# A change to a kernel

A Trainium2 kernel in raw Bass. Each change is traced through the code before it is run; then its result is given, and at the end why.

## The inputs

From the reference program:

~~~python
D_MODEL = 1024
BATCH = 1
SEQ = 256
DEPTH = 2
D_MIX = D_MODEL
POOL_WIDTH = D_MIX // 4
POOL_WINDOWS = (2, 4, 8, 16)
POOL_GROUP = POOL_WIDTH // len(POOL_WINDOWS)
QK_NOPE = 128
QK_ROPE = 64
V_HEAD = 128
ATTN_WIDTH = D_MIX - POOL_WIDTH
N_HEADS = ATTN_WIDTH // V_HEAD
Q_LORA = 384
KV_LORA = 256
IN_WIDTH = POOL_WIDTH + Q_LORA + KV_LORA + QK_ROPE
ROPE_THETA = 10000.0
Q_BLOCK = 128
N_EXPERTS = 64
TOP_K = 8
N_GROUPS = 8
TOPK_GROUPS = 4
D_EXPERT = D_MODEL // 4
ROUTED_SCALE = 2.5
DISPATCH_BLOCK = 256
DEEPNORM_ALPHA = (2.0 * DEPTH) ** 0.25
DEEPNORM_BETA = (8.0 * DEPTH) ** -0.25
LN_EPS = 1e-5
RMS_EPS = 1e-6
kernel_name = "hybrid_pool_mla_moe_deepnorm_adaln"
_drawn_inputs = setup_inputs
def setup_inputs(seed: int = 0) -> dict:
    key = jax.random.key(seed)
    ks = jax.random.split(key, 26)
    L, D, E, F = DEPTH, D_MODEL, N_EXPERTS, D_EXPERT
    def nrm(k, shape, scale):
        return jax.random.normal(k, shape, jnp.float32) * scale
    return {
        "x": nrm(ks[0], (BATCH, SEQ, D), 1.0),
        "c": nrm(ks[1], (BATCH, D), 1.0),
        "positions": (jnp.arange(SEQ, dtype=jnp.int32)[None, :]
                      + jax.random.randint(ks[2], (BATCH, 1), 0, 4096, dtype=jnp.int32)),
        "w_ada": nrm(ks[3], (L, D, 6 * D), D ** -0.5),
        "b_ada": nrm(ks[4], (L, 6 * D), 0.01),
        "w_in": nrm(ks[5], (L, D, IN_WIDTH), D ** -0.5),
        "q_norm_g": 1.0 + nrm(ks[6], (L, Q_LORA), 0.01),
        "kv_norm_g": 1.0 + nrm(ks[7], (L, KV_LORA), 0.01),
        "w_uq": nrm(ks[8], (L, Q_LORA, N_HEADS * (QK_NOPE + QK_ROPE)), Q_LORA ** -0.5),
        "w_ukv": nrm(ks[9], (L, KV_LORA, N_HEADS * (QK_NOPE + V_HEAD)), KV_LORA ** -0.5),
        "w_pool": nrm(ks[10], (L, len(POOL_WINDOWS), POOL_GROUP, POOL_GROUP), POOL_GROUP ** -0.5),
        "pool_scale": 1.0 + nrm(ks[11], (L, POOL_WIDTH), 0.1),
        "w_out": nrm(ks[12], (L, D_MIX, D), DEEPNORM_BETA * D_MIX ** -0.5),
        "ln1_g": 1.0 + nrm(ks[13], (L, D), 0.01),
        "ln1_b": nrm(ks[14], (L, D), 0.01),
        "w_router": nrm(ks[15], (L, D, E), D ** -0.5),
        "router_bias": nrm(ks[16], (L, E), 0.01),
        "w_exp_gate": nrm(ks[17], (L, E, D, F), D ** -0.5),
        "w_exp_up": nrm(ks[18], (L, E, D, F), D ** -0.5),
        "w_exp_down": nrm(ks[19], (L, E, F, D), DEEPNORM_BETA * F ** -0.5),
        "w_sh_gate": nrm(ks[20], (L, D, F), D ** -0.5),
        "w_sh_up": nrm(ks[21], (L, D, F), D ** -0.5),
        "w_sh_down": nrm(ks[22], (L, F, D), DEEPNORM_BETA * F ** -0.5),
        "ln2_g": 1.0 + nrm(ks[23], (L, D), 0.01),
        "ln2_b": nrm(ks[24], (L, D), 0.01),
    }
def setup_inputs(seed=0):
    import zlib
    import numpy as np
    out = dict(_drawn_inputs(seed))
    spreads = {}
    factors = {'q_norm_g': 7.072, 'kv_norm_g': 4.11}
    for name, (base, spread) in spreads.items():
        noise = np.random.default_rng([zlib.crc32(name.encode()), seed]).standard_normal(out[name].shape)
        drawn = base * np.exp(spread * noise) if base else spread * noise
        out[name] = __import__('jax').numpy.asarray(drawn.astype(out[name].dtype))
    for name, factor in factors.items():
        out[name] = (out[name] * factor).astype(out[name].dtype)
    return out
~~~

## The kernel

This version passes the check below. Parts that the changes do not touch are left out, as marked.

~~~python
from contextlib import ExitStack
import numpy as np
import concourse.bass as bass
from concourse import mybir
P = 128
F32 = mybir.dt.float32
F32R = mybir.dt.float32r
I32 = mybir.dt.int32
ALU = mybir.AluOpType
ACT = mybir.ActivationFunctionType
AX_X = mybir.AxisListType.X
NT = 2
T = NT * P
D = 1024
KT = D // P
# ... lines 16 to 19 left out
QL, KVL, ROPE, NOPE, VH = 384, 256, 64, 128, 128
# ... lines 21 to 30 left out
RING = 4
# ... lines 32 to 39 left out
ALPHA = (2.0 * L) ** 0.25
LN_EPS, RMS_EPS = 1e-5, 1e-6
ROUTED = 2.5
SCALE = float(QW) ** -0.5
# ... lines 44 to 50 stand in the diff
WIN_ORDER = (5, 6, 7, 0, 1, 2, 3, 4)
TWO_PI_PARTS = (6.28125, 0.0019350051879882812, 3.0199159819567396e-07)
MAGIC = 12582912.0
SLOT_W = 3 * KT * F
# ... lines 55 to 60 left out
C_ONE = C_UP + P
# ... lines 62 to 112 left out
def decoder_trunk(nc, x, c, positions, w_ada, b_ada, w_in, q_norm_g, kv_norm_g, w_uq, w_ukv, w_pool,
# ... lines 114 to 117 left out
    with ExitStack() as ctx:
# ... lines 119 to 123 left out
        ring = sb("ring", RING * SLOT_W)
        w1_at = -(-nc.sbuf_base // 32) * 32
        w1 = sb("w1", 2 * NT * D + SLOT_W)
# ... lines 127 to 133 left out
        flex = sb("flex", SLOT_W)
# ... lines 135 to 137 left out
        modl = sb("modl", 2 * KT)
# ... lines 139 to 142 left out
        acc0 = sb("acc0", ADA_W)
# ... lines 144 to 151 left out
        win3 = w1[:, 0:KT * INW].rearrange("p (k n) -> p k n", k=KT)
        wout3 = w1[:, 0:KT * D].rearrange("p (k n) -> p k n", k=KT)
        uq3 = w2[:, 0:3 * H * QW].rearrange("p (k n) -> p k n", k=3)
        ukv3 = ring[:, ADA_BUFS * ADA_W:ADA_BUFS * ADA_W + 2 * H * 256].rearrange("p (k n) -> p k n", k=2)
# ... lines 156 to 160 left out
        ones = const[:, C_ONE:C_ONE + P]
        freq = const[:, C_FREQ:C_FREQ + HALF]
        one_of_32 = const[:, C_SEL:C_SEL + 1]
        one_of_4 = const[:, C_SEL4:C_SEL4 + 4]
        g2_col, b2_col = colk[:, 0:KT], colk[:, KT:2 * KT]
        slot_at = [(ring, k * SLOT_W) for k in range(RING)] + [(flex, 0), (w1, 2 * NT * D)]
# ... lines 167 to 171 left out
        def up_w(s):
            return part_w(s, KT * F, KT * F).rearrange("p (k f) -> p k f", k=KT)
        def down_w(s):
            return part_w(s, 2 * KT * F, KT * F).rearrange("p (k d) -> p k d", k=FT)
# ... lines 176 to 183 stand in the diff
        mod_bias = [None, sc_row[:, 0:512], sh_row[:, 0:512]]
        mod_val = [None, sc_row[:, 512:1024], sh_row[:, 512:1024]]
        at = [2 * SLOT_W]
        def carve(n):
            at[0] += n
            return ring[:, at[0] - n:at[0]]
# ... lines 190 to 217 left out
        S = scat[:, T + 2 * D:].rearrange("p (j n) -> p j n", j=NT)
# ... lines 219 to 245 left out
        G = rt(256).rearrange("p (j e) -> p j e", j=NT)
# ... lines 247 to 285 left out
        ps = ctx.enter_context(nc.psum_tensor("ps", [P, 8, 512], F32))
        acc3 = ps[:, 0:4, :].rearrange("p (j h) n -> p j h n", j=NT)
        MOD_BANK = (None, 6, 7)
        LAT_BANK = (4, 5, 7)
# ... lines 290 to 307 stand in the diff
        p0_landed = [sem(f"p0_landed{i}") for i in range(CHUNKS * 2)]
        win_landed = [sem(f"win_landed{i}") for i in range(CHUNKS)]
        gu_landed = [[sem(f"gu_landed{half}_{i}") for i in range(SLOTS // 2)] for half in range(2)]
        down_landed = [sem(f"down_landed{i}") for i in range(SLOTS // 2)]
        def passed(eng):
            eng.sem_inc(s["waits_passed"], 1)
        def btab_value(eng, r):
            return eng.value_load(btab[0:1, ds(r, 1)], min_val=B0, max_val=MAXB)
        def blocks(eng, r):
            begin = btab_value(eng, r)
            return begin, btab_value(eng, r + 1)
        def placed(eng, place):
            return eng.value_load(otab[0:1, ds(place, 1)], min_val=0, max_val=E - 1)
        block = ctx.enter_context(nc.Block())
        def start_counts(eng, counts="", twice="", ones=()):
            for n in counts.split():
                eng.sem_inc(s[n], B0)
            for n in twice.split():
                eng.sem_inc(s[n], 2 * B0)
            for one in ones:
                eng.sem_inc(one, 1)
        @block.sync
        def _(sp):
# ... lines 331 to 334 left out
            def ada_tiles(l, part, kts):
                for kt in kts:
                    n = ADA_JOBS[l][part] + kt
# ... lines 338 to 343 stand in the diff
                    sp.dma_start(mod_bias[part][32 * g:32 * g + 32, :],
                                 src[:, g * 512:(g + 1) * 512].to_broadcast([32, 512])).then_inc(s[f"bias{part}_in"], 16)
            def store_mod(l, part):
                sp.wait_ge(s["mod_val_ready"], l * 2 + part)
                dst = mod_dram[ds(l, 1), part * ADA_W:(part + 1) * ADA_W].rearrange("a (g n) -> (a g) n", g=4)
                sp.dma_start(dst, mod_val[part][0:P:32, :]).then_inc(s["mod_written"], 16)
                sp.wait_ge(s["mod_written"], (l * 2 + part) * 16)
            def lay(w, l):
                return w[ds(l, 1)]
            def load_gate_up(l, half, slots, experts):
                dst, w = ((gate_w, w_exp_gate), (up_w, w_exp_up))[half]
                for slot, e in zip(slots, experts):
                    src = w[ds(l, 1), ds(e, 1)].rearrange("a b (p k) f -> p (a b k) f", k=KT)
                    sp.dma_start(dst(slot), src).then_inc(gu_landed[half][slot // 2], 16)
# ... lines 358 to 360 left out
            def row(dst, src, sm_):
                sp.dma_start(dst, src.to_broadcast([P, D])).then_inc(sm_, 16)
            def load_w_in(l, first, end, piece):
                src = lay(w_in, l).rearrange("a (k p) n -> p (a k) n", p=P)
                sp.dma_start(win3[:, first:end, :], src[:, first:end, :]).then_inc(win_landed[piece], 16)
            def vectors(l):
                sp.dma_start(colv[:, 0:3], lay(q_norm_g, l).rearrange("a (k p) -> p (a k)", p=P)).then_inc(s["vec_in"], 16)
# ... lines 368 to 381 left out
            for l in range(L):
                def mod_row(dst, m, sm_):
                    row(dst, mod_dram[ds(l, 1), m * D:(m + 1) * D], sm_)
                if l == 0:
                    for ck in range(CHUNKS):
                        if ck == CHUNKS - 1:
                            load_w_in(0, 2 * ck, 2 * ck + 2, ck)
                        for half in range(2):
                            kts = slice(half * KT // 2, (half + 1) * KT // 2)
                            for h in range(2):
                                first = h * D + ck * CHUNK_W // 2
                                src = w_ada[0:1, :, first:first + CHUNK_W // 2].rearrange("a (k p) n -> p (a k) n", p=P)
                                sp.dma_start(p0_chunk(ck)[:, kts, h, :], src[:, kts, :]).then_inc(p0_landed[2 * ck + half], 16)
                        if ck < CHUNKS - 1:
                            load_w_in(0, 2 * ck, 2 * ck + 2, ck)
                    sp.dma_start(band_sb, band_dram).then_inc(s["band_in"], 16)
# ... lines 398 to 400 left out
                    sp.wait_ge(s["p0_done"], 3)
                    load_ukv(0)
                    ada_tiles(0, 1, (0, 1, 2, 3))
                    ada_bias(0, 1)
# ... lines 405 to 422 stand in the diff
                    load_w_in(1, 0, 3, 0)
                    load_w_in(1, 3, 5, 1)
                    sp.wait_ge(s["layer_ready"], 1)
                    ada_bias(1, 1)
                    ada_bias(1, 2)
                    vectors(1)
# ... lines 429 to 435 stand in the diff
                if l:
                    sp.wait_ge(s["x2_ready"], NT)
                def load_w_out(first, end):
                    src = lay(w_out, l).rearrange("a (k p) n -> p (a k) n", p=P)
                    sp.dma_start(wout3[:, first:end, :], src[:, first:end, :]).then_inc(s["wout_in"], 16)
                sp.dma_start(router3, lay(w_router, l).rearrange("a (p k) e -> p (a k) e", k=KT)).then_inc(s["router_in"], 16)
                row(lng_row, lay(ln1_g, l), s["rows1_in"])
                row(lnb_row, lay(ln1_b, l), s["rows1_in"])
# ... lines 444 to 448 left out
                sp.wait_ge(s["jobs_done"], (l + 1) * 12)
# ... lines 450 to 452 left out
                load_down(l, (1,), (1,))
                ada_tiles(l, 2, (6, 7))
                sp.wait_ge(s["scores_done"], (l + 1) * H)
# ... lines 456 to 461 stand in the diff
                for dst, src in ((g1_col, lay(ln1_g, l)), (b1_col, lay(ln1_b, l)),
                                 (sc2_col, mod_dram[ds(l, 1), 4 * D:5 * D]), (sh2_col, mod_dram[ds(l, 1), 3 * D:4 * D])):
                    sp.dma_start(dst, src.rearrange("a (p k) -> p (a k)", k=KT)).then_inc(s["cols_in"], 16)
                sp.dma_start(rbias, lay(router_bias, l).to_broadcast([P, E])).then_inc(s["rbias_in"], 16)
# ... lines 466 to 475 stand in the diff
                sp.wait_ge(s["x1_ready"], l + 1)
                mod_row(g_row, 5, s["rows2_in"])
                row(lng_row, lay(ln2_g, l), s["rows2_in"])
                row(lnb_row, lay(ln2_b, l), s["rows2_in"])
                sp.wait_ge(s["sh_up_done"], l + 1)
# ... lines 481 to 483 left out
                sp.wait_ge(s["sh_free"], l + 2)
                passed(sp)
                load_down(l, (3,), (3,))
                sp.wait_ge(s["table_ready"], l + 2)
                passed(sp)
                def refill(l, q, used_round, place):
# ... lines 490 to 492 left out
                    sp.wait_ge(s["gate_done"], used)
                    passed(sp)
                    load_gate_up(l, 0, slots, experts)
                    sp.wait_ge(s["gu_done"], used)
# ... lines 497 to 518 left out
        def _(pe):
            mm = nc.tensor.matmul
# ... lines 521 to 527 left out
            def keep_busy(bank, n, width=512):
                for _ in range(n):
                    mm(ps[:, bank, 0:width], ident, steady[:, 0:width], start=True, stop=True)
# ... lines 531 to 546 left out
            for l in range(L):
                if l == 0:
# ... lines 549 to 560 left out
                    def turn_chunk(c):
                        pe.wait_ge(s["p0_done"], c + 1)
                        for i in range(2):
                            for h in range(2):
                                at_col = c * CHUNK_W + h * CHUNK_W // 2 + i * P
                                last = mm(ps[:, 7, h * KT + 2 * c + i:h * KT + 2 * c + i + 1], acc0[:, at_col:at_col + P],
                                          ones[:, 0:1], start=True, stop=True)
                        last.then_inc(s["p0_columns"], 1)
                    keep_busy(6, 4)
                    turn_chunk(0)
                    for c in range(CHUNKS):
                        pe.wait_ge(win_landed[c], 16)
                        for i in range(2):
                            kt = 2 * c + i
                            pe.wait_ge(s["xT_ready"], kt + 1)
                            project_in(kt, 0, kt == 0, kt == KT - 1)
                            if i and c + 1 < CHUNKS:
# ... lines 578 to 581 left out
                else:
                    def turn_x2(j):
                        pe.wait_ge(s["n2_ready"], j + 1)
                        if j:
                            pe.wait_ge(s["xT_ready"], 2 * KT)
                        tv = t3[:, j, :].rearrange("p (k q) -> p k q", k=KT)
                        for upper_half in (1, 0):
# ... lines 589 to 605 stand in the diff
                                pe.wait_ge(win_landed[(3, 0, 1)[i // 3]], 32)
                            pe.wait_ge(s["xT_ready"], (j + 1) * KT + i + 1)
                            project_in(kt, j, i == 0, i == KT - 1)
                            if j == 0 and i == 5:
                                turn_x2(1)
                pe.wait_ge(s["projA_ready"], l + 1)
                pe.wait_ge(s["projD_ready"], l + 1)
                pe.wait_ge(s["band_in"], (l + 1) * 16)
                for g in range(2):
                    for i in range(2):
                        o = ps[i * 64:(i + 1) * 64, 1, :]
                        u = 2 * g + i
                        mm(o[:, g * T:(g + 1) * T], proj3[:, 0, u * 64:(u + 1) * 64], band0[:, u, :], start=True, stop=False)
                        last = mm(o[:, g * T + P:(g + 1) * T], proj3[:, 1, u * 64:(u + 1) * 64], band1[:, u, :], start=False, stop=True)
                last.then_inc(s["tm_done"], 1)
                for j in range(NT):
                    pe.wait_ge(s["lat_ready"], l * NT + j + 1)
                    for i in range(5):
                        last = tr(ps[:, LAT_BANK[i // 2], (i % 2) * T + j * P:(i % 2) * T + (j + 1) * P],
                                  proj3[:, j, POOL + i * P:POOL + (i + 1) * P], ident)
                        if j == NT - 1 and i in (1, 3, 4):
                            last.then_inc(s["lat_done"], 1)
                pe.wait_ge(s["krp_ready"], l + 1)
# ... lines 629 to 715 left out
                for h in range(H):
# ... lines 717 to 720 left out
                    pe.wait_ge(s["PT_ready"], l * H + h + 1)
                    v = [v3[:, j, h * VH:(h + 1) * VH] for j in range(NT)]
                    mm(ps[:, h, 0:P], v[0], PT[:, h % 2, 0:P], start=True, stop=True)
                    mm(ps[:, h, P:2 * P], v[0], PT[:, h % 2, P:2 * P], start=True, stop=False)
                    mm(ps[:, h, P:2 * P], v[1], PT[:, h % 2, 2 * P:3 * P], start=False, stop=True).then_inc(s["pv_done"], 1)
                pe.wait_ge(s["wout_in"], (l + 1) * 32)
                pe.wait_ge(s["pv_ready"], (l + 1) * H)
                def mix(j, half):
                    for kt in range(KT):
                        last = mm(acc3[:, j, half, :], xT3[:, kt, j * P:(j + 1) * P],
                                  wout3[:, kt, half * 512:(half + 1) * 512], start=kt == 0, stop=kt == KT - 1)
                    last.then_inc(s["mix_done"], 1)
                def turn_normed(j):
                    pe.wait_ge(s["t_ready"], l * NT + j + 1)
                    tv = t3[:, j, :].rearrange("p (q k) -> p k q", k=KT)
                    for kt in range(KT):
                        tr(ps[:, 4 + kt // 2, (kt % 2) * T + j * P:(kt % 2) * T + (j + 1) * P],
                           tv[:, kt, :], ident).then_inc(s["h2T_done"], 1)
                mix(0, 0)
                mix(0, 1)
                pe.wait_ge(s["mod_val_ready"], (l + 1) * 2)
# ... lines 742 to 748 stand in the diff
                        last = mm(ps[:, bank, f * T:(f + 1) * T], w[:, kt, f * P:(f + 1) * P], xT3[:, kt, :],
                                  start=kt == 0, stop=kt == KT - 1)
                    return last
                pe.wait_ge(s["h2A_ready"], (l + 1) * KT)
                pe.wait_ge(s["router_in"], (l + 1) * 16)
                pe.wait_ge(s["sh_landed"], (l + 1) * 48)
                for kt in range(KT):
                    pe.wait_ge(s["h2D_ready"], l * KT + kt + 1)
                    for j in range(NT):
                        last = mm(ps[:, j, 0:E], xT3[:, kt, j * P:(j + 1) * P], router3[:, kt, :],
                                  start=kt == 0, stop=kt == KT - 1)
                    if kt == KT - 1:
                        last.then_inc(s["logits_done"], 1)
                    shared(gate_w(3), 2, 0, (kt,))
                shared(gate_w(3), 2, 1).then_inc(s["sh_gate_done"], 1)
                shared(up_w(3), 3, 0)
                for j in range(NT):
                    for half in range(2):
# ... lines 767 to 769 left out
                        last.then_inc(s["back_done"], 1)
                pe.wait_ge(s["sel_ready"], l + 1)
# ... lines 772 to 897 left out
        def _(act):
# ... lines 899 to 911 left out
            for l in range(L):
                if l == 0:
                    table_for(ACT.Sqrt)
                    for kt in range(KT):
                        act.wait_ge(s["xT_done"], kt // 2 + 1)
                        act.wait_ge(s["modl_ready"], kt // 2 + 1)
                        fn(xT3[:, kt, :], ps[:, 4 + kt // 2 % 2, (kt % 2) * T:(kt % 2 + 1) * T], ACT.Identity,
                           scale=modl[:, KT + kt:KT + kt + 1], bias=modl[:, kt:kt + 1]).then_inc(s["xT_ready"], 1)
                else:
                    table_for(ACT.Sqrt)
                    for j in range(NT):
# ... lines 923 to 925 left out
                        for i, kt in enumerate(WIN_ORDER):
                            if i in (0, 3):
                                act.wait_ge(s["xT_done"], CHUNKS + 2 * j + (1 if i == 0 else 2))
                            fn(xT3[:, kt, j * P:(j + 1) * P], ps[:, X2_BANK[j][kt // 4], (kt % 4) * P:(kt % 4 + 1) * P], ACT.Identity,
                               scale=modl[:, KT + kt:KT + kt + 1], bias=modl[:, kt:kt + 1]).then_inc(s["xT_ready"], 1)
# ... lines 931 to 946 left out
                for k in range(5):
                    act.wait_ge(s["lat_done"], l * 3 + k // 2 + 1)
                    fn(latT3[:, k, :], ps[:, LAT_BANK[k // 2], (k % 2) * T:(k % 2 + 1) * T], ACT.Copy,
                       scale=colv[:, k:k + 1]).then_inc(s["latT_ready"], 1)
                act.wait_ge(s["krT_done"], l + 1)
                fn(krT3, ps[:, 0, :].rearrange("p (v t) -> p v t", v=2), ACT.Copy).then_inc(s["krT_ready"], 1)
                for n in range(2, 12):
                    act.wait_ge(s["jobs_done"], l * 12 + n + 1)
                    b = ps[:, JOB_BANK[n % 5], :]
                    if n < 5:
                        dst, src = qT3[:, 2 * (n - 2):2 * (n - 2) + 2, :], b.rearrange("p (h t) -> p h t", h=2)
                    elif n < 8:
                        dst, src = kT3[:, 2 * (n - 5):2 * (n - 5) + 2, :], b.rearrange("p (h t) -> p h t", h=2)
                    else:
                        j, hh = divmod(n - 8, 2)
                        dst, src = v3[:, j, hh * 3 * VH:(hh + 1) * 3 * VH], b[:, 0:3 * VH]
# ... lines 963 to 990 left out
                for kt in range(KT):
                    act.wait_ge(s["h2T_done"], l * NT * KT + (kt | 1) + 1)
                    fn(xT3[:, kt, 0:P], ps[:, 4 + kt // 2, (kt % 2) * T:(kt % 2) * T + P], ACT.Identity,
                       scale=gain_col[:, kt:kt + 1], bias=offset_col[:, kt:kt + 1]).then_inc(s["h2A_ready"], 1)
# ... lines 995 to 1035 left out
                for j in range(NT):
# ... lines 1037 to 1039 left out
                    fn(G_sb, t3[:, j, :], ACT.Identity, scale=-1.0 / D, accum_out=nmu[:, j:j + 1]).then_inc(s["nmu2_ready"], 1)
                    act.wait_ge(s["nmu2_ready"], n)
                    fn(G_sb, t3[:, j, :], ACT.Square, bias=nmu[:, j:j + 1], accum_out=ssd[:, j:j + 1]).then_inc(s["var2_ready"], 1)
                    act.wait_ge(s["var2_ready"], n)
                    fn(std[:, j:j + 1], ssd[:, j:j + 1], ACT.Sqrt, scale=1.0 / D, bias=eps_ln).then_inc(s["std2_ready"], 1)
        @block.gpsimd
        def _(pool):
            eng = nc.gpsimd
            start_counts(pool, "S_ready rc_ready dist_ready")
            eng.memset(acc0[:, :], 0.0).then_inc(s["acc0_zeroed"], 1)
            eng.memset(eps_ln, LN_EPS)
            eng.memset(eps_rms, RMS_EPS).then_inc(s["eps_set"], 1)
            pool.wait_ge(s["consts_in"], 16)
            eng.tensor_copy(idg[:, 8:8 + P], ident).then_inc(s["ident_ready"], 1)
            for l in range(L):
                def one_hot(count, n):
                    shape = [P, NT, n, P // n]
                    iota = const[:, C_IOTA:C_IOTA + P // n].unsqueeze(1).unsqueeze(1).to_broadcast(shape)
                    eng.tensor_tensor(S.rearrange("p j (g n) -> p j g n", g=n), iota,
                                      Rc[:, :, 0:n].unsqueeze(3).to_broadcast(shape), ALU.subtract).then_inc(s["dist_ready"], 1)
                    pool.wait_ge(s["dist_ready"], count)
                    passed(pool)
# ... lines 1062 to 1068 stand in the diff
                eng.tensor_copy(Rc[:, :, 0:2], R[:, :, 0:2]).then_inc(s["first_link"], 1)
                pool.wait_ge(s["first_link"], l + 1)
                passed(pool)
                one_hot(first + 2 * l + 1, 2).then_inc(s["S_ready"], 1)
                pool.wait_ge(s["gates_split"], 2 * l + 2)
                passed(pool)
                for g in range(2):
                    for j in range(NT):
                        last = eng.tensor_copy(slot_gates[j][:, :, 2 * g:2 * g + 2], G2[:, :, j, g:g + 1].to_broadcast([P, 2, 2]))
                last.then_inc(s["gates_ready"], 1)
                pool.wait_ge(s["ST_done"], first + l + 1)
                passed(pool)
                pool.wait_ge(s["table_ready"], l + 2)
                passed(pool)
                def one_round(rd, place, n):
# ... lines 1084 to 1086 left out
                    pool.wait_ge(s["ST_done"], begin + l)
                    pool.wait_ge(s["rc_ready"], copies + begin)
# ... lines 1089 to 1100 left out
                        eng.tensor_scalar(Rc[:, :, 0:n], Rc[:, :, 0:n], -float(width * QUAD_UNIT), None, ALU.add).then_inc(s["rc_ready"], 1)
# ... lines 1102 to 1111 left out
        def _(dve):
# ... lines 1113 to 1120 left out
            v.tensor_copy(btab[0:1, NROUNDS:NROUNDS + 1], ubase).then_inc(s["table_ready"], 1)
# ... lines 1122 to 1124 left out
            for j in range(NT):
                ins = v.tensor_scalar(ang[:, j, :], freq, posf[:, j:j + 1], None, ALU.mult)
            plink(ins)
            def reduce_angle(dst, quarter):
# ... lines 1129 to 1131 left out
                src = ang
                for part in TWO_PI_PARTS:
                    plink(v.scalar_tensor_tensor(dst, turns, -part, src, ALU.mult, ALU.add))
                    src = dst
# ... lines 1136 to 1140 left out
            for l in range(L):
                def link(ins, own=False):
                    links[1] += 1
                    ins.then_inc(s["dve_link"], 1)
                    dve.wait_ge(s["dve_link"], links[1])
                    if own:
                        passed(dve)
                def mod_value(part, plus_one):
                    n = ADA_JOBS[l][part] + KT - 1
                    if part == 1:
                        dve.wait_ge(s["mod1_summed"], l + 1)
                    else:
                        dve.wait_ge(ada_used[n % ADA_BUFS], n // ADA_BUFS + 2)
                    dve.wait_ge(s[f"bias{part}_in"], (l + 1) * 64)
                    first = v.tensor_tensor(mod_val[part], ps[:, MOD_BANK[part], :], mod_bias[part], ALU.add)
# ... lines 1156 to 1159 left out
                def gate_part(kts):
                    for kt in kts:
                        n = ADA_JOBS[l][1] + kt
                        buf, tile = n % ADA_BUFS, ada_at[n % ADA_BUFS]
                        dve.wait_ge(ada_landed[buf], (n // ADA_BUFS + 1) * 16)
                        passed(dve)
                        if kt == 0:
                            ins = v.tensor_scalar(acc0[:, :], tile, c32v[:, kt, 0:1], None, ALU.mult)
                        else:
# ... lines 1169 to 1174 stand in the diff
                def latents(j):
                    dve.wait_ge(s["std_ready"], l * NT + j + 1)
                    link(v.reciprocal(ssq[:, j, :], rms[:, j, :]))
                    for a, n, k in ((POOL, QL, 0), (POOL + QL, KVL, 1)):
                        ins = v.tensor_scalar(proj3[:, j, a:a + n], proj3[:, j, a:a + n], ssq[:, j, k:k + 1], None, ALU.mult)
                    ins.then_inc(s["lat_ready"], 1)
                if l == 0:
                    dve.wait_ge(s["c32_ready"], 1)
                    dve.wait_ge(s["acc0_bias_in"], 32)
                    for c in range(CHUNKS):
                        part = acc0[:, c * CHUNK_W:(c + 1) * CHUNK_W]
                        for kt in range(KT):
                            if kt % 4 == 0:
                                dve.wait_ge(p0_landed[2 * c + kt // 4], 32)
                            ins = v.scalar_tensor_tensor(part, p0_chunk(c)[:, kt].rearrange("p h n -> p (h n)"), c32v[:, kt, 0:1], part,
                                                         ALU.mult, ALU.add)
                            if kt < KT - 1:
                                link(ins)
                        ins.then_inc(s["p0_done"], 1)
                        dve.wait_ge(s["p0_columns"], c + 1)
                        v.tensor_copy(modl[:, 2 * c:2 * c + 2], ps[:, 7, 2 * c:2 * c + 2])
                        v.tensor_scalar(modl[:, KT + 2 * c:KT + 2 * c + 2], ps[:, 7, KT + 2 * c:KT + 2 * c + 2], 1.0, None,
                                        ALU.add).then_inc(s["modl_ready"], 1)
# ... lines 1198 to 1215 left out
                v.tensor_copy(krp[:, :, 1, ROPE:P], krp[:, :, 0, 0:ROPE]).then_inc(s["krp_ready"], 1)
                dve.wait_ge(s["tm_done"], l + 1)
                v.tensor_copy(tmT3, ps[:, 1, :].rearrange("p (g t) -> p g t", g=2)).then_inc(s["tm_ready"], 1)
# ... lines 1219 to 1221 left out
                for g in range(2):
                    ins = v.tensor_scalar(xT3[:, g, :], ps[:, 1, g * T:(g + 1) * T], colv[:, 5 + g:6 + g], None, ALU.mult)
                ins.then_inc(s["pool_ready"], 1)
                for j in range(NT):
# ... lines 1226 to 1235 left out
                    v.tensor_tensor(rtmp[:, j], q1, si, ALU.mult).then_inc(s["jobsD_ready"], 1)
                    dve.wait_ge(s["jobsD_ready"], l * NT + j + 1)
                    v.tensor_tensor(o2, o2, rtmp[:, j], ALU.add).then_inc(s["qr_ready"], 1)
                gate_part(range(2, KT))
                dve.wait_ge(s["qrT_done"], l + 1)
                def scores(h):
                    dve.wait_ge(s["scores_done"], l * H + h + 1)
                    if h >= 2:
                        dve.wait_ge(s["pT_done"], l * H + h - 1)
# ... lines 1245 to 1247 left out
                    v.tensor_scalar(nmx[:, h, :], mx[:, h, :], -SCALE, None, ALU.mult).then_inc(s["s_ready"], 1)
                scores(0)
                for h in range(H):
                    if h + 1 < H:
                        scores(h + 1)
                    dve.wait_ge(s["exp_ready"], l * H + h + 1)
# ... lines 1254 to 1263 stand in the diff
                        link(v.tensor_tensor(t3[:, j, q], acc3[:, j, half, :], g_row[:, q], ALU.mult))
                        link(v.scalar_tensor_tensor(t3[:, j, q], x3[:, j, q], ALPHA, t3[:, j, q], ALU.mult, ALU.add))
                        ins = v.bn_stats(bn[:, j, 6 * half:6 * half + 6], t3[:, j, q])
                    link(ins, own=True)
                    v.bn_aggr(mv[:, j, :], bn[:, j, :]).then_inc(s["ln_stats"], 1)
                def normalise(j, count):
                    dve.wait_ge(s["ln_std"], count)
                    link(v.reciprocal(rstd[:, j:j + 1], std[:, j:j + 1]))
                    return v.tensor_scalar(t3[:, j, :], t3[:, j, :], mv[:, j, 0:1], rstd[:, j:j + 1], ALU.subtract, ALU.mult)
                def norm_x(j):
                    link(v.tensor_tensor(x3[:, j, :], t3[:, j, :], lng_row, ALU.mult))
# ... lines 1275 to 1280 stand in the diff
                link(v.tensor_tensor(offset_col, offset_col, sh2_col, ALU.add))
# ... lines 1282 to 1287 stand in the diff
                for kt in range(KT):
                    dve.wait_ge(s["h2T_done"], (l * NT + 1) * KT + (kt | 1) + 1)
                    v.tensor_scalar(xT3[:, kt, P:T], ps[:, 4 + kt // 2, (kt % 2) * T + P:(kt % 2 + 1) * T],
                                    gain_col[:, kt:kt + 1], offset_col[:, kt:kt + 1], ALU.mult, ALU.add).then_inc(s["h2D_ready"], 1)
                dve.wait_ge(s["t_ready"], (l + 1) * NT)
                norm_x(0)
                norm_x(1).then_inc(s["x1_ready"], 1)
                dve.wait_ge(s["esc_ready"], l + 1)
                dve.wait_ge(s["rbias_in"], (l + 1) * 16)
# ... lines 1297 to 1301 left out
                for k in range(NT * NG):
                    ins = v.max(t2[:, k, :], ch[:, k, :])
                link(ins)
# ... lines 1305 to 1310 left out
                for j in range(NT):
                    ins = v.tensor_tensor(cmp2[:, j], cmp2[:, j], lower, ALU.mult)
                link(ins)
# ... lines 1314 to 1322 left out
                for j in range(NT):
                    ins = v.max(top8[:, j, :], masked[:, j, :])
                link(ins, own=True)
                for j in range(NT):
                    ins = v.match_replace(sel[:, j, :], top8[:, j, :], masked[:, j, :], -3e38)
# ... lines 1328 to 1333 stand in the diff
                v.tensor_scalar(R, R, -1024.0, None, ALU.add).then_inc(s["R_ready"], 1)
                v.tensor_copy(ecol[0:E, 2:3], ps[0:E, 0, 3 * E:3 * E + 1])
                v.scalar_tensor_tensor(ecol[0:E, 0:1], ps[0:E, 0, 3 * E:3 * E + 1], float(E), const[0:E, C_KEYC:C_KEYC + 1], ALU.mult, ALU.add)
# ... lines 1337 to 1339 left out
                v.tensor_scalar(place[0:E, :], const[0:E, C_ORDER:C_ORDER + E], ecol[0:E, 1:2], None, ALU.is_equal).then_inc(s["place_ready"], 1)
                for n in range(4):
                    j, half = divmod(n, 2)
                    q = slice(half * 512, (half + 1) * 512)
                    dve.wait_ge(s["hi_copied"], l * 4 + n + 1)
                    v.tensor_tensor(hx_lo[:, j, q], ps[:, 4 + n, :], hx_hi[:, j, q].bitcast(F32), ALU.subtract).then_inc(s["hx_ready"], 1)
# ... lines 1346 to 1348 left out
                for j in range(NT):
                    ins = v.tensor_scalar(G[:, j, :], G[:, j, :], grec[:, j:j + 1], ROUTED, ALU.mult, ALU.mult)
                link(ins)
                v.tensor_copy(G2[:, 0], G).then_inc(s["gates_split"], 1)
                dve.wait_ge(s["gates_split"], 2 * l + 1)
                v.tensor_tensor(G2[:, 1], G, G2[:, 0].bitcast(F32), ALU.subtract).then_inc(s["gates_split"], 1)
                dve.wait_ge(s["shsil_ready"], l + 1)
                dve.wait_ge(s["sh_up_done"], l + 1)
                v.tensor_tensor(shmid.rearrange("p k t -> p (k t)"), shsil, ps[:, 3, :], ALU.mult).then_inc(s["shmid_ready"], 1)
# ... lines 1358 to 1360 left out
                v.tensor_tensor(kweighted, cnt, const[0:1, C_WEIGHT:C_WEIGHT + E], ALU.mult).then_inc(s["order_read"], 1)
# ... lines 1362 to 1369 left out
                for rd, (a, b) in enumerate(((0, 4), (4, 6))):
                    ins = v.tensor_reduce(km[:, :, rd:rd + 1], kc[:, :, a:b].unsqueeze(2), AX_X, ALU.max)
# ... lines 1372 to 1375 left out
                v.tensor_copy(ubase, kcum[:, NROUNDS - 1:NROUNDS]).then_inc(s["table_ready"], 1)
# ... lines 1377 to 1387 left out
                def parts(b, half, bank):
                    hi, lo = (y[:, half * 512:(half + 1) * 512] for y in (y_hi, y_lo))
                    dve.wait_ge(s["down_done"], b * 2 + half + 1)
                    v.tensor_copy(hi, ps[:, bank, :]).then_inc(s["hi_ready"], 1)
                    dve.wait_ge(s["hi_ready"], b * 2 + half + 1)
                    return v.tensor_tensor(lo, ps[:, bank, :], hi.bitcast(F32), ALU.subtract)
                with dve.Fori(0, NROUNDS) as r:
                    begin, end = blocks(dve, r)
                    with dve.Fori(begin, end) as b:
                        dve.wait_ge(s["scat_done"], b)
                        turned(b).then_inc(s["ST_ready"], 1)
                        dve.wait_ge(s["sil_ready"], b + 1)
                        dve.wait_ge(s["gu_done"], b + 1)
                        dve.wait_ge(s["midT_done"], b)
                        dve.wait_ge(s["ST_ready"], b + 1)
                        passed(dve)
                        v.scalar_tensor_tensor(mid, ps[:, B_1, 0:F], gslot, sil, ALU.mult, ALU.mult).then_inc(s["mid_ready"], 1)
                        dve.wait_ge(s["midT_done"], b + 1)
                        dve.wait_ge(s["down_done"], b * 2)
                        v.tensor_copy(midT.rearrange("p k n -> p (k n)"), ps[:, B_T, 0:FT * P]).then_inc(s["midT_ready"], 1)
                        parts(b, 0, B_0).then_inc(s["y0_ready"], 1)
                        parts(b, 1, B_F).then_inc(s["y1_ready"], 1)
                total = btab_value(dve, NROUNDS)
                dve.wait_ge(s["scat_done"], total)
                dve.wait_ge(s["hT_ready"], (total + l + 1) * 2)
# ... lines 1413 to 1430 stand in the diff
                        norm_x(j).then_inc(s["x2_ready"], 1)
                    dve.wait_ge(s["x2_ready"], NT)
                    continue
                for j in range(NT):
                    for half in range(2):
                        q = slice(half * 512, (half + 1) * 512)
                        link(v.tensor_tensor(t3[:, j, q], acc3[:, j, half, :], g_row[:, q], ALU.mult))
                        ins = v.scalar_tensor_tensor(t3[:, j, q], x3[:, j, q], ALPHA, t3[:, j, q], ALU.mult, ALU.add)
                    ins.then_inc(s["sum2_ready"], 1)
                for j in range(NT):
                    dve.wait_ge(s["std2_ready"], j + 1)
                    v.reciprocal(rstd[:, j:j + 1], std[:, j:j + 1])
                    for half in range(2):
                        n, q = j * 2 + half + 1, slice(half * 512, (half + 1) * 512)
                        v.scalar_tensor_tensor(x3[:, j, q], t3[:, j, q], nmu[:, j:j + 1], lng_row[:, q], ALU.add, ALU.mult).then_inc(s["part2_ready"], 1)
                        dve.wait_ge(s["part2_ready"], n)
                        v.scalar_tensor_tensor(x3[:, j, q], x3[:, j, q], rstd[:, j:j + 1], lnb_row[:, q], ALU.mult, ALU.add).then_inc(s["x2_ready"], 1)
                dve.wait_ge(s["x2_ready"], (L - 1) * NT + 2 * NT)
_INS = ["x", "c", "positions", "w_ada", "b_ada", "w_in", "q_norm_g", "kv_norm_g", "w_uq", "w_ukv", "w_pool",
# ... lines 1450 to 1465 left out
~~~

## The check

Each version is built for the chip and then run in the instruction-level simulator with its race detector on. The run must end, and the outputs must be finite and agree with the reference within bounds. A version can fail by a data race, a semaphore race, a deadlock, NaN or inf, wrong values, a read of memory that it has not written, or a refusal by the build. The simulator fills memory that was never written with NaN and refuses most reads of bytes that still belong to an earlier tile.

## Change 1, to the kernel above

~~~diff
--- before.py
+++ after.py
@@ -44,7 +44,8 @@
 NEG = -1e30
 ADA_W = 2048
 ADA_BUFS = 4
-ADA_JOBS = ((None, 0, 8), (None, 16, 24))
+ADA_JOBS = ((None, 0, 8), (None, 24, 32))
+NEXT_JOB = 16
 CHUNKS = 4
 CHUNK_W = 2 * D // CHUNKS
 P0_W = KT * CHUNK_W
@@ -176,8 +177,6 @@
         c32v = c32[:, :].rearrange("p (k n) -> p k n", k=KT)
         ada_at = [ring[:, i * ADA_W:(i + 1) * ADA_W] for i in range(3)] + [w1[:, 4 * ADA_W:5 * ADA_W]]
         ada = [a.rearrange("p (g n) -> p g n", g=4) for a in ada_at]
-        next_at = [ring[:, i * ADA_W:(i + 1) * ADA_W] for i in range(6)] + [w1[:, 4 * ADA_W:5 * ADA_W], flex[:, 0:ADA_W]]
-        next_p0 = [a.rearrange("p (g n) -> p g n", g=4) for a in next_at]
         def p0_chunk(c):
             base = c * P0_W if c < 3 else 2 * SLOT_W + NT * INW
             return ring[:, base:base + P0_W].rearrange("p (k h n) -> p k h n", k=KT, h=2)
@@ -290,18 +289,19 @@
         X2_BANK = ((4, 5), (5, 7))
         JOB_BANK = (2, 3, 4, 5, 7)
         B_F, B_T, B_0, B_1 = 4, 5, 6, 7
+        P0_COL = 448
         names = """consts_in x_in c_in pos_in eps_set cT_done c32_ready bias1_in bias2_in mod_val_ready acc0_zeroed acc0_bias_in
-        mod1_summed p0_done p0_evicted p0_columns cols2_in modl_ready mod_written n2_ready rope_ready layer_ready
-        xT_done xT_ready proj_done projA_ready projD_ready ssq_ready std_ready lat_ready krp_ready band_in tm_done
-        tm_ready lat_done latT_ready krT_done krT_ready vec_in wpool_in pool_done pool_ready jobs_done jobsA_ready
-        jobsD_ready uq_in ukv_in qr_ready qrT_done qrT_ready scores_done s_ready exp_ready probs_ready pT_done PT_ready
-        pv_done pv_ready wout_in mix_done rows1_in rows2_in ln_stats ln_std cols_in t_ready h2A_ready h2D_ready
-        first_link gates_ready table_warm back_done order_read x1_ready x2_ready sum2_ready nmu2_ready var2_ready
-        std2_ready part2_ready h2T_done router_in rbias_in logits_done esc_ready sh_up_done R_ready shsil_ready
-        shmid_ready sel_ready sh_gate_done rank_done table_ready sh_landed gate_done S_ready gath_done hT_ready gu_done
-        sil_ready mid_ready midT_done midT_ready down_done ST_done ST_ready y0_ready y1_ready scat_done sh_free
-        out_done ang_ready hi_ready place_ready order_done rc_ready ident_ready gates_split hi_copied hx_ready G_ready
-        gT_done dve_link waits_passed dist_ready""".split()
+        mod1_summed p0_done p0_columns cols2_in modl_ready mod_written n2_ready rope_ready layer_ready xT_done xT_ready
+        proj_done projA_ready projD_ready ssq_ready std_ready lat_ready krp_ready band_in tm_done tm_ready lat_done
+        latT_ready krT_done krT_ready vec_in wpool_in pool_done pool_ready jobs_done jobsA_ready jobsD_ready uq_in
+        ukv_in qr_ready qrT_done qrT_ready scores_done s_ready exp_ready probs_ready pT_done PT_ready pv_done pv_ready
+        wout_in mix_done rows1_in rows2_in ln_stats ln_std cols_in t_ready h2A_ready h2D_ready first_link gates_ready
+        table_warm back_done order_read x1_ready x2_ready sum2_ready nmu2_ready var2_ready std2_ready part2_ready
+        h2T_done router_in rbias_in logits_done esc_ready sh_up_done R_ready shsil_ready shmid_ready sel_ready
+        sh_gate_done rank_done table_ready sh_landed gate_done S_ready gath_done hT_ready gu_done sil_ready mid_ready
+        midT_done midT_ready down_done ST_done ST_ready y0_ready y1_ready scat_done sh_free out_done ang_ready hi_ready
+        place_ready order_done rc_ready ident_ready gates_split hi_copied hx_ready G_ready gT_done dve_link
+        waits_passed dist_ready""".split()
         s = {n: sem(n) for n in names}
         ada_landed = [sem(f"ada_landed{i}") for i in range(ADA_BUFS)]
         ada_used = [sem(f"ada_used{i}") for i in range(ADA_BUFS)]
@@ -338,6 +338,12 @@
                     sp.wait_ge(ada_used[n % ADA_BUFS], n // ADA_BUFS + 1)
                     src = w_ada[ds(l, 1), kt * P:(kt + 1) * P, part * ADA_W:(part + 1) * ADA_W]
                     sp.dma_start(ada[n % ADA_BUFS], src.rearrange("a p (g n) -> p (a g) n", g=4)).then_inc(ada_landed[n % ADA_BUFS], 16)
+            def next_tiles(kts):
+                for kt in kts:
+                    n = NEXT_JOB + kt
+                    sp.wait_ge(ada_used[n % ADA_BUFS], n // ADA_BUFS + 1)
+                    src = w_ada[1:2, kt * P:(kt + 1) * P, 0:ADA_W]
+                    sp.dma_start(ada_at[n % ADA_BUFS], src.rearrange("a p n -> p (a n)")).then_inc(ada_landed[n % ADA_BUFS], 16)
             def ada_bias(l, part):
                 src = b_ada[ds(l, 1), part * ADA_W:(part + 1) * ADA_W]
                 for g in range(4):
@@ -405,18 +411,8 @@
                     ada_bias(0, 2)
                 else:
                     quads, used = btab_value(sp, NROUNDS - 1), btab_value(sp, NROUNDS)
-                    sp.wait_ge(s["gu_done"], quads)
-                    passed(sp)
-                    def next_tiles(kts):
-                        for kt in kts:
-                            src = w_ada[1:2, kt * P:(kt + 1) * P, 0:ADA_W]
-                            sp.dma_start(next_p0[kt], src.rearrange("a p (g n) -> p (a g) n", g=4)).then_inc(p0_landed[kt], 16)
-                    next_tiles((0, 1, 3, 7))
-                    sp.wait_ge(s["acc0_zeroed"], 2)
-                    sp.dma_start(acc0[0:P:32, 0:512], b_ada[1:2, 0:ADA_W].rearrange("a (g n) -> (a g) n", g=4)).then_inc(s["acc0_bias_in"], 16)
                     sp.wait_ge(s["down_done"], quads * 2)
                     passed(sp)
-                    next_tiles((2, 4, 5, 6))
                     load_w_in(1, 5, 8, 3)
                     sp.wait_ge(s["gath_done"], (used + 1) * 2)
                     passed(sp)
@@ -429,7 +425,6 @@
                     sp.dma_start(band_sb, band_dram).then_inc(s["band_in"], 16)
                     load_uq(1)
                     load_pool(1)
-                    sp.wait_ge(s["p0_done"], CHUNKS + 1)
                     load_ukv(1)
                     ada_tiles(1, 1, (0, 1, 2, 3))
                 sp.wait_ge(s["proj_done"], (l + 1) * NT)
@@ -456,6 +451,10 @@
                 for half in range(2):
                     load_gate_up(l, half, (2,), (2,))
                 load_down(l, (2,), (2,))
+                if l == 0:
+                    sp.wait_ge(s["acc0_zeroed"], 2)
+                    sp.dma_start(acc0[0:1, :], b_ada[1:2, 0:ADA_W]).then_inc(s["acc0_bias_in"], 16)
+                    next_tiles((0, 1, 2, 3))
                 store_mod(l, 1)
                 store_mod(l, 2)
                 mod_row(g_row, 2, s["rows1_in"])
@@ -466,10 +465,15 @@
                 if l == 0:
                     for dst, src in ((g2_col, lay(ln2_g, 0)), (b2_col, lay(ln2_b, 0))):
                         sp.dma_start(dst, src.rearrange("a (k p) -> p (a k)", p=P)).then_inc(s["cols2_in"], 16)
+                if l == 0:
+                    next_tiles((4, 5, 6, 7))
                 sp.wait_ge(s["pv_ready"], (l + 1) * H)
                 sp.dma_start(gate_w(3), lay(w_sh_gate, l).rearrange("a (p k) f -> p (a k) f", k=KT)).then_inc(s["sh_landed"], 16)
                 sp.dma_start(up_w(3), lay(w_sh_up, l).rearrange("a (p k) f -> p (a k) f", k=KT)).then_inc(s["sh_landed"], 16)
                 sp.dma_start(down_w(3), lay(w_sh_down, l).rearrange("a (k p) d -> p (a k) d", p=P)).then_inc(s["sh_landed"], 16)
+                if l == 0:
+                    for n in range(NEXT_JOB + 4, NEXT_JOB + 7):
+                        sp.wait_ge(ada_used[n % ADA_BUFS], n // ADA_BUFS + 2)
                 for half in range(2):
                     load_gate_up(l, half, (0,), (0,))
                 load_down(l, (0,), (0,))
@@ -589,17 +593,7 @@
                             for k in range(4):
                                 last = tr(ps[:, X2_BANK[j][upper_half], k * P:(k + 1) * P], tv[:, 4 * upper_half + k, :], ident)
                             last.then_inc(s["xT_done"], 1)
-                    for kt in range(KT):
-                        pe.wait_ge(p0_landed[kt], 48)
-                        for g in range(4):
-                            last = mm(ps[32 * g:32 * g + 32, 6, :], c32v[:, kt, :], next_p0[kt][:, g, :],
-                                      start=kt == 0, stop=kt == KT - 1)
-                    last.then_inc(s["p0_done"], 1)
                     turn_x2(0)
-                    pe.wait_ge(s["p0_evicted"], 1)
-                    for i in range(4):
-                        last = mm(ps[:, 7, i:2 * KT:4], acc0[:, i * P:(i + 1) * P], one_of_4, start=True, stop=True)
-                    last.then_inc(s["p0_columns"], 1)
                     for j in range(NT):
                         for i, kt in enumerate(WIN_ORDER):
                             if j == 0 and i in (0, 3, 6):
@@ -742,7 +736,13 @@
                 mix(1, 0)
                 turn_normed(0)
                 mix(1, 1)
-                keep_busy(0, 4)
+                if l == 0:
+                    pe.wait_ge(s["p0_done"], CHUNKS + 1)
+                    for i in range(2 * KT):
+                        last = mm(ps[:, 0, P0_COL + i:P0_COL + i + 1], acc0[:, i * P:(i + 1) * P], ones[:, 0:1], start=True, stop=True)
+                    last.then_inc(s["p0_columns"], 1)
+                else:
+                    keep_busy(0, 4)
                 turn_normed(1)
                 def shared(w, bank, f, kts=range(KT)):
                     for kt in kts:
@@ -1062,7 +1062,7 @@
                     return eng.tensor_scalar(S, S, 0.0, None, ALU.is_equal)
                 if l == 0:
                     pool.wait_ge(s["mod1_summed"], 1)
-                    eng.memset(acc0[:, 0:512], 0.0).then_inc(s["acc0_zeroed"], 1)
+                    eng.memset(acc0[:, :], 0.0).then_inc(s["acc0_zeroed"], 1)
                 first = B0 if l == 0 else last
                 pool.wait_ge(s["R_ready"], l + 1)
                 passed(pool)
@@ -1169,6 +1169,14 @@
                             ins = v.scalar_tensor_tensor(acc0[:, :], tile, c32v[:, kt, 0:1], acc0[:, :], ALU.mult, ALU.add)
                         ins.then_inc(ada_used[buf], 1)
                         dve.wait_ge(ada_used[buf], n // ADA_BUFS + 2)
+                def next_part(kts):
+                    for kt in kts:
+                        n = NEXT_JOB + kt
+                        buf = n % ADA_BUFS
+                        dve.wait_ge(ada_landed[buf], (n // ADA_BUFS + 1) * 16)
+                        ins = v.scalar_tensor_tensor(acc0[:, :], ada_at[buf], c32v[:, kt, 0:1], acc0[:, :], ALU.mult, ALU.add)
+                        ins.then_inc(ada_used[buf], 1)
+                        dve.wait_ge(ada_used[buf], n // ADA_BUFS + 2)
                 def project_out():
                     dve.wait_ge(s["proj_done"], (l + 1) * NT)
                     v.tensor_copy(proj3[:, 1, :].rearrange("p (b n) -> p b n", b=2), ps[:, 2:4, 0:HW]).then_inc(s["projD_ready"], 1)
@@ -1254,10 +1262,8 @@
                     link(v.reciprocal(rsm[:, h, :], sm[:, h, :]))
                     v.tensor_scalar(sP[:, h % 2, 0:P], sP[:, h % 2, 0:P], rsm[:, h, 0:1], None, ALU.mult)
                     v.tensor_scalar(sP[:, h % 2, P:3 * P], sP[:, h % 2, P:3 * P], rsm[:, h, 1:2], None, ALU.mult).then_inc(s["probs_ready"], 1)
-                def norm_stats(j, done, between=None):
+                def norm_stats(j, done):
                     for half in range(2):
-                        if half and between:
-                            between()
                         q = slice(half * 512, (half + 1) * 512)
                         if done is not None:
                             dve.wait_ge(done, (l * NT + j) * 2 + half + 1)
@@ -1275,6 +1281,9 @@
                     return v.tensor_tensor(x3[:, j, :], x3[:, j, :], lnb_row, ALU.add)
                 mod_value(1, None).then_inc(s["mod_val_ready"], 1)
                 mod_value(2, slice(0, 64)).then_inc(s["mod_val_ready"], 1)
+                if l == 0:
+                    dve.wait_ge(s["acc0_bias_in"], 48)
+                    next_part(range(6))
                 dve.wait_ge(s["cols_in"], (l + 1) * 64)
                 v.tensor_tensor(gain_col, g1_col, sc2_col, ALU.mult)
                 link(v.tensor_tensor(offset_col, b1_col, sc2_col, ALU.mult))
@@ -1282,6 +1291,9 @@
                 dve.wait_ge(s["rows1_in"], (l + 1) * 48)
                 norm_stats(0, s["mix_done"])
                 normalise(0, l * 2 * NT + 1).then_inc(s["t_ready"], 1)
+                if l == 0:
+                    next_part((6, 7))
+                    dve.sem_inc(s["p0_done"], 1)
                 norm_stats(1, s["mix_done"])
                 normalise(1, l * 2 * NT + 2).then_inc(s["t_ready"], 1)
                 dve.wait_ge(s["mix_done"], (l + 1) * 4)
@@ -1328,6 +1340,13 @@
                 link(ins)
                 v.tensor_tensor(sel, sel, masked, ALU.not_equal).then_inc(s["sel_ready"], 1)
                 dve.wait_ge(s["sel_ready"], l + 1)
+                if l == 0:
+                    dve.wait_ge(s["p0_columns"], CHUNKS + 1)
+                    dve.wait_ge(s["cols2_in"], 32)
+                    shift, scale = (ps[:, 0, a:a + KT] for a in (P0_COL, P0_COL + KT))
+                    v.scalar_tensor_tensor(modl[:, KT:2 * KT], scale, 1.0, g2_col, ALU.add, ALU.mult)
+                    link(v.scalar_tensor_tensor(b2_col, scale, 1.0, b2_col, ALU.add, ALU.mult))
+                    v.tensor_tensor(modl[:, 0:KT], shift, b2_col, ALU.add).then_inc(s["modl_ready"], 1)
                 dve.wait_ge(s["rank_done"], l + 1)
                 rk = ps[:, 0, 0:NT * E].rearrange("p (j e) -> p j e", j=NT)
                 link(v.scalar_tensor_tensor(R, rk, 1024.0, sel, ALU.add, ALU.mult))
@@ -1413,18 +1432,8 @@
                 dve.wait_ge(s["rows2_in"], (l + 1) * 48)
                 if l + 1 < L:
                     dve.sem_inc(s["layer_ready"], 1)
-                    def fold():
-                        dve.wait_ge(s["p0_done"], CHUNKS + 1)
-                        dve.wait_ge(s["acc0_bias_in"], 48)
-                        v.tensor_tensor(acc0[:, 0:512], ps[:, 6, :], acc0[:, 0:512], ALU.add).then_inc(s["p0_evicted"], 1)
-                        dve.wait_ge(s["p0_columns"], CHUNKS + 1)
-                        dve.wait_ge(s["cols2_in"], 32)
-                        shift, scale = ps[:, 7, 0:KT], ps[:, 7, KT:2 * KT]
-                        v.scalar_tensor_tensor(modl[:, KT:2 * KT], scale, 1.0, g2_col, ALU.add, ALU.mult)
-                        link(v.scalar_tensor_tensor(b2_col, scale, 1.0, b2_col, ALU.add, ALU.mult))
-                        v.tensor_tensor(modl[:, 0:KT], shift, b2_col, ALU.add).then_inc(s["modl_ready"], 1)
                     for j in range(NT):
-                        norm_stats(j, None, fold if j else None)
+                        norm_stats(j, None)
                         normalise(j, NT + j + 1).then_inc(s["n2_ready"], 1)
                     dve.wait_ge(s["n2_ready"], NT)
                     for j in range(NT):
~~~

### Trace

**Step 1. Hunks in order.**
- `ADA_JOBS` for layer 1 moves to 24 and 32; `NEXT_JOB = 16` takes jobs 16 to 23.
- `next_at` and `next_p0` (ring, w1 and flex tiles) go.
- `P0_COL = 448` appears; the semaphore `p0_evicted` goes.
- SP gains `next_tiles` through the four `ada_at` buffers.
- SP's layer 1 prologue loses the old tile loads, the `gu_done` wait with its `passed`, the bias DMA and the `p0_done` wait.
- Layer 0's SP gains the bias DMA, two `next_tiles` groups and waits on `ada_used` before slot 0 is loaded.
- PE loses the layer 1 column work; in layer 0, 16 one-column matmuls into bank 0, columns 448 to 463, replace `keep_busy(0, 4)`.
- Pool's memset covers all of `acc0`.
- DVE gains `next_part`, called twice, an increment of `p0_done`, and a fold into `modl` after `sel_ready`; the old `fold` and `between` go.

**Step 2. Job counts.** `ada_used` has to start at 1, since job 0 waits for `n // ADA_BUFS + 1` = 1. For buffer 0, jobs 0, 4, 8, 12 bring it to 5. Job 16 waits for 5, and job 20 waits for 6, which DVE's use of 16 supplies. Job 20's use gives 7, and job 24 of layer 1 waits for 7. For buffer 3, job 23 reaches 7 and job 39 reaches 11, the value that `mod_value(2)` needs in layer 1 (39 // 4 + 2). `ada_landed` is 80 after job 16 and 96 after job 20, as `(n // ADA_BUFS + 1) * 16` asks. PE's and DVE's increments of one buffer are chained by SP's wait and the landing, so no count can be met by the wrong one.

**Step 3. Can SP and DVE block each other?** SP waits `acc0_zeroed` >= 2, supplied by Pool after `mod1_summed`; Pool has nothing later than its start-up before it. Jobs 16 to 19 wait for PE's use of 12 to 15, and all those tiles are already issued. Then `store_mod` waits for DVE's two `mod_val_ready`, which precede `next_part(range(6))`. DVE takes 16 to 19; SP, after column DMAs with no wait printed among them, issues 20 to 23 as `ada_used` reaches 6. DVE takes 20 and 21, does `norm_stats(0)`, then 22 and 23. SP's wait for 7 on buffers 0, 1, 2 needs job 22, which depends on `cols_in`, `rows1_in` and `mix_done`. The first two are issued earlier by SP; mix(0, ·) needs `wout_in` and `pv_ready`, not the slot 0 load. There is no cycle.

**Step 4. PE against DVE.** PE waits `t_ready` 1 in `turn_normed(0)`, does `mix(1, 1)`, then waits `p0_done` >= 5. Layer 0's chunks gave 4, and `dve.sem_inc(s["p0_done"], 1)` gives 5 after `normalise(0)`. A bare sequencer increment is not a completion signal, yet `next_part` ends each tile with `dve.wait_ge(ada_used[buf], n // ADA_BUFS + 2)`, met by the vector instruction itself. So acc0 is complete when PE reads it.

**Step 5. Buffers.** `ada_at` is ring 0:6144 (slot 0, SLOT_W = 6144) and w1 8192:10240. `wout3` is w1 0:8192, so it does not overlap. Slot 0's new loads wait for jobs 20 to 22. Job 23's bytes are slot 5's down part; its load lines are left out, but `x1_ready` and `sh_up_done` precede lines 497 to 518. In layer 1, `load_ukv(1)` (ring 8192:11264) and `ada_tiles(1, 1, ...)` come after `layer_ready`, which DVE gives after `scat_done` reaches `total`; the expert reads are over. The dropped `gu_done` wait is covered by `down_done` at `quads * 2`, issued by the same PE after it.

**Step 6. acc0 and its layout.** Pool zeroes all 2048 columns after `mod1_summed`; the bias goes to row 0 after `acc0_zeroed` 2; DVE waits `acc0_bias_in` 48. Multiplying `acc0[:, i*P:(i+1)*P]` by a ones column sums over partitions: columns 0 to 7 are shift, 8 to 15 scale, with partition q of column k holding element k*128+q. That agrees with `g2_col` loaded as `(k p) -> p k`. Layer 1's `gate_part` overwrites acc0 only after DVE's `p0_columns` wait.

**Step 7. Do columns 448 to 463 of bank 0 survive?** At the matmuls, DVE has finished reading banks 0 and 1 for j = 0 (`t_ready` 1), so the write side is ordered. The logits then write `ps[:, 0, 0:E]` with `start` at kt 0. The Trainium skill's PSUM page says a first matmul clears the bank's written-bits but not the data, so the 16 columns keep their values. Ranks occupy 0:128 and the key column 192 in the printed reads. Values are intact.

**Step 8. Who uses bank 0 while the fold reads it?** DVE's order is:
`v.tensor_tensor(sel, sel, masked, ALU.not_equal).then_inc(s["sel_ready"], 1)`, then its own `sel_ready` wait, `p0_columns`, `cols2_in`, then two instructions and a third that read `ps[:, 0, 448:464]`, then `dve.wait_ge(s["rank_done"], l + 1)`.
PE's order is `pe.wait_ge(s["sel_ready"], l + 1)`, then lines 772 on, left out. Their product is fixed by DVE's next read: `rk = ps[:, 0, 0:NT * E]` after `rank_done`, so PE writes ranks into bank 0 between `sel_ready` and `rank_done`.

Is there an order between those rank matmuls and the fold's reads? The only signal DVE gives after `sel_ready` in this stretch is the new `modl_ready`, plus the `dve_link` that DVE itself awaits. `modl_ready` comes with the last fold read, but no hunk adds a PE wait on it. `R_ready`, `place_ready` and `hx_ready` follow `rank_done`, so PE cannot have waited for them before the ranks. PE is thus released by the very increment that also lets the fold start.

Disjoint columns do not help. The PSUM page says that a TensorE write and a VectorE read in one bank and quadrant at once raise a collision, at disjoint columns too, and that guarding goes by bank. Both accesses span all 128 partitions. In the previous version DVE did nothing in bank 0 between `sel_ready` and `rank_done`, so this pair is new.

**Step 9. Remaining places.** `modl` for layer 0 was read by ACT at the start, long before, through `xT_ready` and PE. The `b2_col` product is linked before its use, and each fold instruction has a single PSUM input, which VectorE may take. The `modl_ready` count becomes 5, as with the old fold.

**Step 10. Weighing.** Counts, buffers and layout hold, and no deadlock appears. The one fault is in step 8: unordered access to PSUM bank 0 by PE's rank matmuls and DVE's fold on every run of layer 0. The hidden rank lines could only rescue it with a wait that no unchanged line could have been given. The forecast is a reported bank conflict.

Verdict before the run: it fails with a data race (chance of passing: 7 in 100).

### Result

The version failed with a data race.

~~~text
PsumBankConflict: PSUM bank conflict (core 0): DVE READ(ps) and the earlier PE WRITE(ps) both use PSUM bank 0, partitions 0-31, and nothing orders them: the earlier instruction is PE instruction #369 and engine DVE is only synchronized with PE instructions through #333.
Prior Instruction I-1509 :  PE Matmult out=[dt.float32@ps_set+64:[[4096, 128], [1, 64]]] in=[dt.float32@flex_set+4800:[[6144, 128], [1, 64]], dt.float32@const_set+512:[[1135, 128], [1, 128]]] start_tensor_calc=False stop_tensor_calc=True tile_size=(128, 128) tile_position=(0, 0) 
Current Instruction I-10466 : DVE TensorScalarPtr wait:S[cols2_in]>=32 out=[dt.float32@modl_set+8:[[16, 128], [1, 8]]] in=[dt.float32@ps_set+456:[[4096, 128], [1, 8]], 1, dt.float32@colk_set:[[16, 128], [1, 8]]] op0=AluOpType.add reverse0=False op1=AluOpType.mult reverse1=False apply_transpose=False is_tensor_scalar_addr=False is_scalar_tensor_tensor=True is_tensor_tensor_scan=False negate_second_output=False 
~~~

## Trying a fix

Step 8 found this fault. PE instruction #369 writes `ps_set+64`, 64 columns of bank 0; the DVE instruction waiting on `cols2_in` reads `ps_set+456`, the fold's `scale`. DVE knows PE only through #333. The fold has to finish before the `sel_ready` increment that releases the ranks.

~~~diff
--- before.py
+++ after.py
@@ -1339,6 +1339,4 @@
                     ins = v.match_replace(sel[:, j, :], top8[:, j, :], masked[:, j, :], -3e38)
                 link(ins)
-                v.tensor_tensor(sel, sel, masked, ALU.not_equal).then_inc(s["sel_ready"], 1)
-                dve.wait_ge(s["sel_ready"], l + 1)
                 if l == 0:
                     dve.wait_ge(s["p0_columns"], CHUNKS + 1)
@@ -1348,4 +1346,6 @@
                     link(v.scalar_tensor_tensor(b2_col, scale, 1.0, b2_col, ALU.add, ALU.mult))
                     v.tensor_tensor(modl[:, 0:KT], shift, b2_col, ALU.add).then_inc(s["modl_ready"], 1)
+                v.tensor_tensor(sel, sel, masked, ALU.not_equal).then_inc(s["sel_ready"], 1)
+                dve.wait_ge(s["sel_ready"], l + 1)
                 dve.wait_ge(s["rank_done"], l + 1)
                 rk = ps[:, 0, 0:NT * E].rearrange("p (j e) -> p j e", j=NT)
~~~

The fold now precedes the vector instruction that raises `sel_ready`, so PE's ranks come after its three reads. DVE has already waited for `esc_ready`, which likely follows `logits_done` and ACT's read of the logits; PE's transposes before `sel_ready` likely use banks 4 to 7. No count or space changes, and both awaited inputs are issued earlier. The remaining risk is a hidden use of bank 0 or a second fault that this one hid. Chance of passing: 83 in 100.

The patched version passed the check.

The run confirms that the bank 0 conflict is gone and that no second fault followed; it was not run on a chip. The patch cures the fault by order, giving up the fold's overlap with PE's ranks. "The fold has to finish before the `sel_ready` increment" is too strong: a fold after `rank_done` would also follow those writes. The try guessed at the `esc_ready` and transpose lines, and the pass does not print them.

## Why change 1 failed

The deciding rule is the PSUM page's: two engines may not access one bank and quadrant at once, even at disjoint columns. Before the change the fold read bank 7, and PE's `turn_x2(1)`, which writes that bank, waited for the second `n2_ready`, raised after the fold. On a chip, per that page, an overlap raises `PSUM_COLLISION` and colliding reads mostly get wrong data, so `modl` could be corrupted.

The trace in hindsight. Step 8 decided it, by asking what orders PE's rank matmuls against the fold's reads; the message confirms that pair.

Recounted and holding: `ada_used` values 5, 6, 7 and 11, `p0_done` 5, `modl_ready` 5, ring 8192:11264, w1 8192:10240.

Step 8 inferred the rank writes from DVE's read, since their lines are left out; the message bears that inference out. Step 5 left slot 5's load lines open, and step 2 deduced the starting count of 1. The pass of the patched version, which keeps those parts unchanged, is consistent with both.

To carry over. When a change parks values in spare columns of a PSUM bank for a later read, list every access by another engine to that bank in the quadrants that hold the values, at any column, until the last read finishes, and find the wait that orders each one. Disjoint columns and data that survives do not supply that order.
